# A change to a kernel

A Trainium2 kernel in raw Bass. Each change is traced through the code before it is run; then its result is given, and at the end why.

## The inputs

From the reference program:

~~~python
D_MODEL = 2048
BATCH = 1
SEQ = 256
DEPTH = 1
N_MIXERS = 2
N_HEADS = 16
HEAD_DIM = 128
N_KV_GROUPS = 4
HEADS_PER_GROUP = N_HEADS // N_KV_GROUPS
CMP_BLOCK = 32
CMP_STRIDE = 16
CMP_HIDDEN = 2 * HEAD_DIM
SEL_BLOCK = 64
SEL_TOPK = 16
WINDOW = 512
Q_BLOCK = 128
N_GATES = 3
KV_WIDTH = N_KV_GROUPS * HEAD_DIM
NSA_IN_COLS = N_HEADS * HEAD_DIM + 6 * KV_WIDTH + N_GATES * N_HEADS
REL_BUCKETS = 32
REL_MAX_DIST = 128
SSM_GROUP = 16
SSM_GROUPS = D_MODEL // SSM_GROUP
SSM_STATE = 64
D_FF = ((8 * D_MODEL + 2) // 3 + 255) // 256 * 256
N_NSA_LAYERS = (DEPTH + N_MIXERS - 1) // N_MIXERS
N_S5_LAYERS = DEPTH // N_MIXERS
RMS_EPS = 1e-6
NEG_INF = -1e30
FORCE_SCORE = 1e9
CHUNK = 64
MLSTM_HEADS = 8
MLSTM_WIDTH = D_MODEL
MLSTM_HEAD_DIM = MLSTM_WIDTH // MLSTM_HEADS
QK_CONV_WIDTH = 4
POOL_GROUPS = 4
POOL_WIDTH = D_MODEL // 2
POOL_GROUP_DIM = POOL_WIDTH // POOL_GROUPS
POOL_WINDOWS = (2, 4, 8, 16)
_drawn_inputs = setup_inputs
def setup_inputs(seed=0):
    out = dict(first_inputs(seed))
    for name, value in second_inputs(seed + 1).items():
        if name != "x":
            out[name + "_2"] = value
    return out
def setup_inputs(seed=0):
    import zlib
    import numpy as np
    out = dict(_drawn_inputs(seed))
    spreads = {}
    factors = {'mix_norm_g': 3.259,
     'cmp_pos_k': 7.917,
     'mlstm_i_bias_2': 64.0,
     'qk_conv_b_2': 8.0,
     'mlstm_norm_w_2': 3.088,
     'ffn_norm_g': 4.253,
     'cmp_pos_v': 2.715}
    for name, (base, spread) in spreads.items():
        noise = np.random.default_rng([zlib.crc32(name.encode()), seed]).standard_normal(out[name].shape)
        drawn = base * np.exp(spread * noise) if base else spread * noise
        out[name] = jnp.asarray(drawn.astype(out[name].dtype))
    for name, factor in factors.items():
        out[name] = (out[name] * factor).astype(out[name].dtype)
    return out
~~~

## The kernel

This version passes the check below. Parts that the changes do not touch are left out, as marked.

~~~python
import math
from contextlib import ExitStack, contextmanager
import numpy as np
import concourse.bass as bass
from concourse import mybir
F32 = mybir.dt.float32
F32R = mybir.dt.float32r
ACT = mybir.ActivationFunctionType
ALU = mybir.AluOpType
P = 128
S = 256
D = 2048
TT = S // P
KT = D // P
HEADS, GROUPS, DH = 16, 4, 128
HPG = HEADS // GROUPS
CB, CS = 32, 16
NC = (S - CB) // CS + 1
# ... lines 19 to 21 left out
CH = 2 * DH
# ... lines 23 to 27 left out
BLK, FT = 512, 4
HB, HT = BLK // 2, FT // 2
# ... lines 30 to 34 left out
NUP = FF // BLK
# ... lines 36 to 39 left out
C_VC = C_G1 + 1
C_Q = C_VC + 4 * NB
C_OUT = C_Q + 4 * NB
# ... lines 43 to 46 left out
C_WO = C_MG + 4 * NMG
CHUNKS = C_WO + 4 * NB
NARROW = (C_G1, C_ML + NB)
B_KV, B_G1, B_VC, B_Q = 0, 8, 9, 13
B_OUT = B_Q + 2 * GROUPS
B_UP = B_OUT + 6
B_DOWN = B_UP + 4 * NUP
B_ML = B_DOWN + 8
B_MG = B_ML + 1 + 4 * 12
# ... lines 56 to 61 stand in the diff
O_SEL, O_CMP, O_WIN = 0, TRI, TRI + 32
PCOLS = O_WIN + TRI
Q_CONV, K_CONV, N_W, P_SC, P_W = 0, 20, 40, 44, 46
P_BAND = P_W + TT * PG
CUR = P_BAND + TT * S
MIX, FFN, FINAL, PRE, POST = range(5)
WARM_UP = 14
ATT_SLOTS = 12
ML_LINKS = 32
def real(gi, n):
    return n < HPG and (not isinstance(gi, int) or gi * HPG + n >= 0)
class Pos:
    def __init__(self, base, i=0, n=0):
        if isinstance(i, int):
            base, i, n = base + i * n, 0, 0
        assert n % RING == 0
        self.base, self.i, self.n = base, i, n
    def at(self, j):
        return self.base + j if self.n == 0 else self.i * self.n + (self.base + j)
    def slot(self, j):
        return (self.base + j) % RING
    def lap(self, j):
        lap = (self.base + j) // RING
        return lap if self.n == 0 else self.i * (self.n // RING) + lap
    def exists(self, j):
        return self.n != 0 or self.base + j < CHUNKS
    def after_first_lap(self, j):
        return self.n != 0 or self.base + j >= RING
class Chain:
    def __init__(self, engine, done):
        self.engine, self.done, self.start, self.k, self.i, self.per = engine, done, 0, 0, 0, 0
    def link(self, instruction):
        self.k += 1
        instruction.then_inc(self.done, 1)
        base = self.start + self.k
        self.engine.wait_ge(self.done, base if isinstance(self.i, int) else self.i * self.per + base)
    @contextmanager
    def loop(self, start, end, per):
        self.start, self.k = self.start + self.k, 0
        with self.engine.Fori(start, end) as i:
            self.i, self.per = i, per
            self.start -= start * per
            yield i
            assert self.k == per, (self.k, per)
        self.start, self.k, self.i, self.per = self.start + end * per, 0, 0, 0
def program(nc, d):
    ctx = ExitStack()
    def sb(name, shape, dt=F32, scope=ctx):
        return scope.enter_context(nc.sbuf_tensor(name, shape, dt))
# ... lines 111 to 116 left out
    ident = sb("ident", [P, P])
    ones = sb("ones", [P, P])
# ... lines 119 to 121 left out
    sq = sb("sq", [P, FT, S])
    cross = sb("cross", [P, HT, S])
    rms = sb("rms", [P, 5, S + TT])
    rtmp = sb("rtmp", [P, S + TT])
    with ExitStack() as s1:
        k_all = sb("k_all", [P, GROUPS, KC + 2 * S], scope=s1)
        v_sw = sb("v_sw", [P, 2, TT, GROUPS * DH], scope=s1)
        bias = sb("bias", [P, HEADS, S + TT * NC], scope=s1)
        gate = sb("gate", [P, HEADS, 3, TT], scope=s1)
# ... lines 131 to 144 stand in the diff
        with ExitStack() as s1b:
            kv_c = sb("kv_c", [P, 2, GROUPS, S], scope=s1b)
            blk_in = sb("blk_in", [P, CB, GROUPS, NC], scope=s1b)
            blk_hl = sb("blk_hl", [P, 2, CB, LOW + GROUPS * NC], F32R, scope=s1b)
        with ExitStack() as s1c:
# ... lines 150 to 156 stand in the diff
            total = [sb(f"total{n}", [P, 3, TT], scope=s1c) for n in range(2)]
            share = [sb(f"share{n}", [P, 3, TT], scope=s1c) for n in range(2)]
    with ExitStack() as s2:
        f_lead = sb("f_lead", [P, 8], scope=s2)
        f_hl = sb("f_hl", [P, FKT, 2, S], F32R, scope=s2)
        f_a = sb("f_a", [P, FT, S], scope=s2)
        f_b = sb("f_b", [P, FT, S], scope=s2)
    with ExitStack() as s3:
        ya_lead = sb("ya_lead", [P, 8], scope=s3)
        ya_hl = sb("ya_hl", [P, KT, 2, S], F32R, scope=s3)
        yb_hl = sb("yb_hl", [P, 2 * len(POOLS), 2, S], F32R, scope=s3)
        with ExitStack() as s3a:
            cur = sb("cur", [P, CUR], scope=s3a)
            decay = sb("decay", [P, MH, TRI], scope=s3a)
# ... lines 171 to 174 left out
            vm = sb("vm", [P, TT, BLK], scope=s3a)
# ... lines 176 to 178 left out
            pm = sb("pm", [P, TRI], scope=s3a)
            pm_t = sb("pm_t", [P, TRI], scope=s3a)
# ... lines 181 to 197 left out
    causal = vm[:, 0, 0:TRI]
    tri = vm[:, 1, 0:P]
    g_row = vm[0:MH, 1, P:P + S]
    sets = [ctx.enter_context(nc.psum_tensor(f"set{n}", [P, 2 * BLK], F32)) for n in range(2)]
    m_01 = ctx.enter_context(nc.psum_tensor("misc01", [P, 2 * BLK], F32))
    m = [m_01[:, 0:BLK], m_01[:, BLK:2 * BLK]] + [ctx.enter_context(nc.psum_tensor(f"misc{n}", [P, BLK], F32)) for n in (2, 3)]
# ... lines 204 to 220 left out
    hid_ready, hid_done, hid_copied, kvc_sum, kvc_ready = sem("hid_ready"), sem("hid_done"), sem("hid_copied"), sem("kvc_sum"), sem("kvc_ready")
    vg_ready, bg_in = sem("vg_ready"), sem("bg_in")
    scores_done, masked, exps_done = sem("scores_done"), sem("masked"), sem("exps_done")
    share_ready, probs_ready = sem("share_ready"), sem("probs_ready")
    pt_done, pt_ready, o_done, o_ready = sem("pt_done"), sem("pt_ready"), sem("o_done"), sem("o_ready")
# ... lines 226 to 244 left out
    x_sq = [sq[:, :, :], q_t[:, :, :]] + [k_flat[:, n * FT * S:(n + 1) * FT * S].rearrange("p (a s) -> p a s", s=S) for n in range(2)]
    def sums(unit):
        both = sets[unit % 2][:, :].rearrange("p (f m s) -> p f m s", f=HT, m=2)
# ... lines 248 to 250 left out
    def rows(n, count=FT):
        return row(n).unsqueeze(1).to_broadcast([P, count, S])
# ... lines 253 to 256 left out
    def parts(at, j):
# ... lines 258 to 271 left out
    def _(sp):
# ... lines 273 to 288 left out
        with sp.Fori(2, CHUNKS // RING) as i:
# ... lines 290 to 300 left out
    def _(pool):
        own = Chain(pool, pool_own)
# ... lines 303 to 306 left out
        own.link(g.memset(ident[:, :], 0.0))
        g.affine_select(out=ident[:, :], in_=ident[:, :], compare_op=ALU.not_equal, fill=1.0, base=0,
                        pattern=[[-1, P]], channel_multiplier=1).then_inc(consts, 1)
        pool.wait_ge(chunks_done, 2)
        for dst, name in ((w2[:, :, :, :], "w2"), (pos[:, :, :], "pos"), (valid[:, :], "valid")):
# ... lines 312 to 320 left out
        g.memset(bias[:, :, S + near:S + NC], NEG)
        own.link(g.tensor_copy(bias[:, :, S + NC:S + 2 * NC], bias[:, :, CB - 1:S:CS]))
        def load_bias(gi):
            pool.dma_start(bias_g[:, :, :], bias[:, bass.ds(gi * HPG, HPG), :]).then_inc(bg_in, 16)
        def group(gi, first=False, last_group=False):
            for n in range(HPG):
                if n == 1:
                    if not first:
                        pool.wait_ge(o_done, gi * HPG)
                    for b in range(2):
                        g.tensor_copy(v_g[:, b, :, :], v_sw[:, b, :, bass.ds(gi * DH, DH)])
                    g.tensor_copy(v_cg[:, :], v_c[:, gi, :]).then_inc(vg_ready, 1)
                if n == HPG - 1 and not last_group:
                    pool.wait_ge(masked, gi * HPG + HPG)
# ... lines 335 to 350 stand in the diff
        for dst, name in ((sel, "sel"), (causal, "causal"), (tri, "tri"), (g_bias[:, :], "g_bias")):
            pool.dma_start(dst, d[name]).then_inc(decay_in, 16)
        pool.dma_start(cur[:, :], d["cur"][0]).then_inc(cur_in, 16)
        pool.wait_ge(decay_ready, MH // 2)
        g.tensor_copy(dec[:, :, :], decay[:, 0:2, :]).then_inc(dec_ready, 1)
        with pool.Fori(1, 4) as i:
            pool.wait_ge(cur_free, i)
            g.tensor_copy(dec[:, :, :], decay[:, bass.ds(i * 2, 2), :]).then_inc(dec_ready, 1)
            pool.dma_start(cur[:, :], d["cur"][i]).then_inc(cur_in, 16)
# ... lines 360 to 365 left out
    def _(act):
        own = Chain(act, act_own)
        a = nc.scalar.activation
        def split(at, j):
# ... lines 370 to 374 left out
            high, _, whole = parts(at, j)
            a(high, whole, ACT.Copy).then_inc(hi_ready, 1)
        def take_cross(done, unit, src, dst):
# ... lines 378 to 380 left out
            a(dst, src, ACT.Copy).then_inc(crossed, 1)
        def splits(at, count, extras=None, unit=None, the_set=0):
            for j in range(count):
# ... lines 384 to 386 left out
                if extras and j in extras:
                    extras[j]()
            if unit is not None:
                take_cross(at.at(count), unit + 1, sums(the_set + 1)[1], cross[:, :, :])
        def operand(kt, n):
            gain = gain2[:, kt] if n is None else gains[:, n, kt]
            a(x_hl[:, kt, 0, :], h[:, kt, :], ACT.Copy, scale=gain).then_inc(xh_ready, 1)
# ... lines 394 to 401 left out
        def operands(n):
            act.wait_ge(x_in[n], 16)
            for kt in range(4 * n, 4 * n + 4):
                operand(bass.ds(kt, 1), MIX)
        start = Pos(C_KV)
        act.wait_ge(ones_ready, 1)
        a(stat[:, 0, 0:1], ones[:, 0:1], ACT.Copy)
        act.wait_ge(gains_in, 16)
        act.wait_ge(x_in[0], 16)
        operand(bass.ds(0, 1), MIX)
        operand(bass.ds(1, 1), MIX)
        act.wait_ge(raw_ready[0], 16)
        a(w_hl[0][:, 0, 0:BLK], raw[0][:, 0:BLK], ACT.Copy).then_inc(hi_half, 1)
        operand(bass.ds(2, 1), MIX)
        operand(bass.ds(3, 1), MIX)
        a(w_hl[0][:, 0, BLK:], raw[0][:, BLK:], ACT.Copy).then_inc(hi_ready, 1)
# ... lines 418 to 426 left out
        splits(Pos(C_KV + NB), NB, {3: lambda: root(MIX, 1)}, B_KV + 2)
        for n in range(2):
            def blk_high(n=n):
                act.wait_ge(blk_in_ready, 2 * n + 2)
                a(blk_hl[:, n, :, 0:GROUPS * NC], blk_in[:, :, :, :].rearrange("p l g c -> p l (g c)"),
                  ACT.Copy).then_inc(blk_h_ready, 1)
# ... lines 433 to 436 left out
        def hidden_gelu(n):
            act.wait_ge(taken, B_VC + 2 * n + 2)
# ... lines 439 to 441 left out
        for n in range(2):
            splits(Pos(C_VC + 2 * n * NB), 2 * NB, {2: lambda: hidden_gelu(0)} if n else {1: gate_sigmoid})
            take_cross(C_VC + 2 * (n + 1) * NB, B_VC + 2 * n, m[3 - n][LOW:LOW + GROUPS * NC, 0:CH],
                       cross[0:GROUPS * NC, 0, :])
        def exps(gi, n):
            act.wait_ge(masked, gi * HPG + (n + 1))
            pr = prob[n % 2]
            for b, t, lo, w in ((1, 0, O_SEL, P), (1, 1, O_SEL + P, S), (0, 0, O_CMP, NC),
                                (0, 1, O_CMP + 16, NC), (2, 0, O_WIN, P), (2, 1, O_WIN + P, S)):
                last = a(pr[:, lo:lo + w], pr[:, lo:lo + w], ACT.Exp, bias=ntop[:, b, t:t + 1],
                         accum_out=total[n % 2][:, b, t:t + 1])
            last.then_inc(exps_done, 1)
        def take_pt(gi, n):
            act.wait_ge(pt_done, gi * HPG + (n + 1))
# ... lines 456 to 464 stand in the diff
                if real(gi, n - 2):
                    take_pt(gi, n - 2)
                if real(gi, n - 1):
                    exps(gi, n - 1)
        def attentions(gi, slots=NB):
            return {s: lambda s=s: attention(gi, s) for s in range(slots)}
        splits(Pos(C_Q), NB, {0: lambda: hidden_gelu(1)}, B_Q, B_Q)
        splits(Pos(C_Q + NB), NB, attentions(0), B_Q + 2, B_Q)
        with act.Fori(1, GROUPS - 1) as gi:
            splits(Pos(C_Q + NB, gi, NB), NB, attentions(gi), gi * 2 + (B_Q + 2), B_Q)
# ... lines 475 to 484 left out
        def up(i, first):
# ... lines 486 to 490 left out
            a(f_hl[:, bass.ds(i * FT, FT), 0, :], f_b[:, :, :], ACT.Copy).then_inc(fh_ready, 1)
        up(0, True)
        with act.Fori(1, NUP) as i:
# ... lines 494 to 509 left out
        def ya_high(i):
            act.wait_ge(ya_made, i + 1)
            a(ya_hl[:, bass.ds(i * FT, FT), 0, :], hn, ACT.Copy).then_inc(yah_ready, 1)
        def mlstm(i, first):
# ... lines 514 to 526 left out
            def yb_high():
                act.wait_ge(yb_made, i + 1)
                a(yb_hl[:, bass.ds(i * 2, 2), 0, :], t2[:, 2:4, :], ACT.Copy).then_inc(ybh_ready, 1)
# ... lines 530 to 546 left out
            def take_pmt(n):
                act.wait_ge(mpt_done, i * 2 + (n + 1))
                a(pm_t[:, :], m[1][:, 0:TRI], ACT.Copy).then_inc(mpt_ready, 1)
# ... lines 550 to 561 left out
        with act.Fori(1, 4) as i:
            mlstm(i, False)
        def merge(i, extras=None):
            splits(Pos(C_MG, i, NMG), NB, extras, i * 8 + B_MG, B_MG)
# ... lines 566 to 573 left out
            a(m_hl[:, bass.ds(i * FT, FT), 0, :], m_t[:, :, :], ACT.Copy).then_inc(mh2_ready, 1)
        merge(0, {0: lambda: zg_sigmoid(3), 2: lambda: ya_high(3)})
        with act.Fori(1, 4) as i:
            merge(i)
        def scale_y(n):
            act.wait_ge(taken, B_WO + 2 * n + 2)
            for kt in range(n * FT, (n + 1) * FT):
                last = a(y_t[:, kt, :], out_t[:, kt, :], ACT.Copy, scale=gains[:, POST, kt:kt + 1])
# ... lines 582 to 595 left out
    def _(dve):
        own = Chain(dve, dve_own)
        v = nc.vector
        tt, stt = v.tensor_tensor, v.scalar_tensor_tensor
        def split(at, j):
# ... lines 601 to 603 left out
            high, low, whole = parts(at, j)
            tt(low, whole, high.bitcast(F32), ALU.subtract).then_inc(lo_ready, 1)
        def splits(at, count, extras=None, urgent=None, half=None):
            for j in range(count):
# ... lines 608 to 613 left out
                if extras and j in extras:
                    extras[j]()
# ... lines 616 to 623 left out
        def operand(kt, n, count):
            gain = gain2[:, kt] if n is None else gains[:, n, kt]
            dve.wait_ge(xh_ready, count)
            stt(x_hl[:, kt, 1, :], h[:, kt, :], gain, x_hl[:, kt, 0, :].bitcast(F32),
                ALU.mult, ALU.subtract).then_inc(x_ready, 1)
        def variance(count, bank=0, width=S + TT):
# ... lines 630 to 632 left out
        v.memset(ones[:, :], 1.0).then_inc(ones_ready, 1)
        def operands(kts):
            for kt in kts:
                operand(bass.ds(kt, 1), MIX, kt + 1)
# ... lines 637 to 640 left out
        tt(w_hl[0][:, 1, 0:BLK], raw[0][:, 0:BLK], w_hl[0][:, 0, 0:BLK].bitcast(F32), ALU.subtract)
        operands(range(2, 4))
        dve.wait_ge(hi_ready, 1)
        tt(w_hl[0][:, 1, BLK:], raw[0][:, BLK:], w_hl[0][:, 0, BLK:].bitcast(F32), ALU.subtract).then_inc(lo_ready, 1)
# ... lines 645 to 666 left out
        def take_block(at, unit, the_set, no_cross, dst, norm, scale=None, free=None, **steps):
            low, high = halves(dst)
            def take_low():
                if free:
                    dve.wait_ge(*free)
                take(unit, the_set, no_cross, low, norm, scale)
            splits(at, NB, half=take_low, **steps)
            take(unit + 1, the_set + 1, no_cross, high, norm, scale)
        def take_tokens(number, dsts, norm, width=BLK):
# ... lines 676 to 691 left out
        def norm_values():
            dve.wait_ge(rms_ready, 1)
            dve.wait_ge(taken, B_KV + 2)
            own.link(tt(kv_c[:, 0, :, :], kv_c[:, 0, :, :], rows(MIX), ALU.mult))
# ... lines 696 to 699 left out
        def first_normed():
            norm_values()
            take(B_KV + 2, B_KV + 2, 0, low_rows, MIX)
        splits(Pos(C_KV + NB), NB, {2: lambda: variance(1)}, half=first_normed)
        take(B_KV + 3, B_KV + 3, 0, high_rows, MIX)
        v.memset(blk_hl[:, :, :, GROUPS * NC:LOW].bitcast(F32), 0.0)
        for n in range(2):
            def blk_input(n=n):
# ... lines 708 to 710 left out
                for half in range(2):
                    src = kv_c[:, n, :, :].rearrange("p g (c l) -> p l g c", l=CS)[:, :, :, half:half + NC]
                    tt(blk_in[:, half * CS:(half + 1) * CS, :, :], src,
                       pos[:, n, half * CS:(half + 1) * CS].unsqueeze(2).unsqueeze(3)
                       .to_broadcast([P, CS, GROUPS, NC]), ALU.add).then_inc(blk_in_ready, 1)
            def blk_low(n=n):
                dve.wait_ge(blk_h_ready, n + 1)
                tt(blk_hl[:, n, :, LOW:], blk_in[:, :, :, :].rearrange("p l g c -> p l (g c)"),
                   blk_hl[:, n, :, 0:GROUPS * NC].bitcast(F32), ALU.subtract).then_inc(blk_ready, 1)
            def take_keys(half, n=n):
# ... lines 721 to 726 left out
                tt(dst, dst, rows(MIX, HT).rearrange(split_in_two, t=TT), ALU.mult).then_inc(taken, 1)
# ... lines 728 to 733 left out
        tt(g_sig[:, ::-1], g_sig[:, ::-1], rms[0:3 * HEADS, MIX, 0:S], ALU.mult).then_inc(taken, 1)
        def gates_out():
# ... lines 736 to 738 left out
                                     m[0][:, t * 48:(t + 1) * 48].rearrange("p (b h) -> p h b", b=3))
            own.link(last)
            tt(gate[:, :, 0, :], gate[:, :, 0, :], valid[:, :].unsqueeze(1).to_broadcast([P, HEADS, TT]),
               ALU.mult).then_inc(gates_ready, 1)
        for n in range(2):
            splits(Pos(C_VC + 2 * n * NB), 2 * NB, None if n else {8: gates_out})
            take_tokens(B_VC + n, [v_sw[:, n, t, :] for t in range(TT)], MIX)
            dve.wait_ge(crossed, B_G1 + 2 + n)
            own.link(tt(hid_in[:, n, :], m[3 - n][0:GROUPS * NC, 0:CH], cross[0:GROUPS * NC, 0, :], ALU.add))
# ... lines 748 to 759 stand in the diff
                dve.wait_ge(bg_in, gi * 16 + 16)
            dve.wait_ge(scores_done, head + 1)
            if not (isinstance(gi, int) and gi * HPG + n < 2):
                dve.wait_ge(pt_done, head - 1)
            pr = prob[n % 2]
            pair = "p (t c) -> p t c"
            pr_c = pr[:, O_CMP:O_CMP + 32].rearrange(pair, t=TT)[:, :, 0:NC]
            for t in range(TT):
                c = (1 - t) * K1
                tt(pr_c[:, t, :], m[0][:, c:c + NC], bias_g[:, n, S + t * NC:S + (t + 1) * NC], ALU.add)
# ... lines 770 to 772 left out
            for b, t, out, src, add in (
                    (1, 0, pr[:, O_SEL:O_SEL + P], m[0][:, K1 + KC:K1 + KC + P], early),
                    (1, 1, pr[:, O_SEL + P:O_SEL + TRI].rearrange(in_two, t=TT), whole[:, :, KC:KC + P], late),
                    (2, 0, pr[:, O_WIN:O_WIN + P], m[1][:, K1:K1 + P], early),
                    (2, 1, pr[:, O_WIN + P:O_WIN + TRI].rearrange(in_two, t=TT), whole[:, :, KC + P:K1], late)):
# ... lines 778 to 780 left out
            last = v.tensor_reduce(top[:, 0, :], pr_c, mybir.AxisListType.X, ALU.max)
            own.link(last)
            v.tensor_scalar(flat(ntop[:, :, :]), flat(top[:, :, :]), -1.0, None, ALU.mult).then_inc(masked, 1)
        def make_share(gi, n):
            head = gi * HPG + n
# ... lines 786 to 789 left out
            if not (isinstance(gi, int) and gi * HPG + n < 2):
                dve.wait_ge(probs_ready, head - 1)
            tt(share[n % 2][:, :, :], total[n % 2][:, :, :],
               gate[:, bass.ds(head, 1), :, :].rearrange("p a b t -> p (a b) t"), ALU.mult).then_inc(share_ready, 1)
        def take_head(gi, n):
            head = gi * HPG + n
            dve.wait_ge(o_done, head + 1)
# ... lines 797 to 799 left out
            low = o_hl[:, bass.ds(head, 1), 1, :].rearrange("p a (t s) -> p (a t) s", t=TT)
            own.link(v.tensor_copy(high, src))
            tt(low, src, high.bitcast(F32), ALU.subtract).then_inc(o_ready, 1)
        def heads_out(gi, slots=NB):
            return {2 * n: lambda n=n: take_head(gi, n - 3) for n in range((slots + 1) // 2) if real(gi, n - 3)}
        def softmax_step(gi, n):
            if real(gi, n - 1):
                make_share(gi, n - 1)
            if real(gi, n):
                mask_scores(gi, n)
# ... lines 810 to 816 stand in the diff
            take_block(Pos(C_Q + NB, gi, NB), gi * 2 + (B_Q + 2), B_Q, NO_CROSS_Q, q_t[:, :, ::-1], MIX, q_scale,
                       extras=heads_out(gi), urgent=softmaxes(gi))
        def add_to_h(number, kts):
            own.link(tt(h[:, kts, :], sums(number)[0], h[:, kts, :], ALU.add))
            tt(h[:, kts, :], sums(number)[1], h[:, kts, :], ALU.add).then_inc(taken, 1)
        def out_operands(n, count):
            dve.wait_ge(taken, count)
            for f in range(FT):
                operand(bass.ds(n * FT + f, 1), FFN, n * FT + (KT + f + 1))
        def out_block(n):
# ... lines 827 to 843 left out
        def up(i, first):
# ... lines 845 to 851 left out
            else:
                take_block(Pos(C_UP, i, 2 * NB), i * 4 + B_UP, B_UP, NO_CROSS_UP, f_a, FFN)
# ... lines 854 to 856 left out
            take_block(Pos(C_UP + NB, i, 2 * NB), i * 4 + (B_UP + 2), B_UP, NO_CROSS_UP, f_b, FFN, extras={1: gated})
# ... lines 858 to 861 left out
            tt(f_hl[:, kts, 1, :], f_b[:, :, :], f_hl[:, kts, 0, :].bitcast(F32), ALU.subtract).then_inc(f_ready, 1)
        up(0, True)
        with own.loop(1, NUP, 5) as i:
# ... lines 865 to 887 left out
        def ya_low(i):
            dve.wait_ge(yah_ready, i + 1)
            kts = bass.ds(i * FT, FT)
            tt(ya_hl[:, kts, 1, :], hn, ya_hl[:, kts, 0, :].bitcast(F32), ALU.subtract).then_inc(ya_ready, 1)
        def mlstm(i, first):
# ... lines 893 to 919 left out
            def gate_inputs():
                dve.wait_ge(gt_done, 1)
                dve.wait_ge(decay_in, 64)
                own.link(tt(g_pre[:, :, :], m[3][:, 0:TT * 2 * MH].rearrange("p (t h) -> p t h", t=TT),
                            g_bias[:, :].unsqueeze(1).to_broadcast([P, TT, 2 * MH]), ALU.add))
                forget = g_pre[:, :, MH:2 * MH]
                stt(g_t[:, 0, :, :], forget, -1.0, forget, ALU.mult, ALU.min).then_inc(g2_pre, 1)
            def log_forget():
                dve.wait_ge(g2_log, 1)
                stt(g_t[:, 0, :, :], g_pre[:, :, MH:2 * MH], 0.0, g_t[:, 1, :, :], ALU.min, ALU.subtract).then_inc(g2_f, 1)
            def cumulated():
# ... lines 931 to 933 left out
                tt(g_t[:, 2, :, :], g_pre[:, :, 0:MH], sums, ALU.subtract).then_inc(g_ready, 1)
# ... lines 935 to 937 left out
            def arguments(pair):
                dve.wait_ge(g_bc_done, 1)
                for k in (2 * pair, 2 * pair + 1):
                    src = m[pair][:, (k % 2) * S:(k % 2) * S + S]
                    for t in range(TT):
                        part = slice(t * P, (t + 1) * P + t * P)
# ... lines 944 to 946 left out
                if pair == MH // 2 - 1:
                    own.link(last)
                    for t in range(TT):
                        last = stt(emm[:, t, :], g_max[:, :, t], -1.0, g_t[:, 1, t, :], ALU.mult, ALU.subtract)
# ... lines 951 to 963 left out
            def yb_low():
                dve.wait_ge(ybh_ready, i + 1)
                kts = bass.ds(i * 2, 2)
                tt(yb_hl[:, kts, 1, :], t2[:, 2:4, :], yb_hl[:, kts, 0, :].bitcast(F32), ALU.subtract).then_inc(yb_ready, 1)
# ... lines 968 to 988 left out
            if first:
                extras = {0: z_silu, 1: gate_inputs, 2: take_pooled, 3: log_forget, 4: together(take_mixed, cumulated),
                          6: together(yb_low, row_copy)}
            else:
                extras = {0: z_silu, 2: take_pooled, 4: take_mixed, 6: yb_low}
# ... lines 994 to 997 left out
            if first:
                args = [lambda k=k: arguments(k) for k in range(MH // 2)]
                extras = taps | {4: args[0], 5: together(q_silu, args[1]), 6: args[2], 7: args[3]}
            else:
                extras = taps | {5: q_silu}
            take_block(*ml_block(i, 2), ml_set(i, 2), NO_CROSS_ML, cq[:, :, 3:S + 3], PRE, free=(conv_ready, i * 2 + 1),
                       extras=extras)
# ... lines 1005 to 1052 left out
            take_block(*ml_block(i, 4), ml_set(i, 4), NO_CROSS_ML, t1, PRE,
                       extras={2: lambda: head_probs(0), 5: lambda: head_out(0), 6: lambda: head_probs(1)})
# ... lines 1055 to 1066 left out
        def merge(i, extras=None):
            take_block(Pos(C_MG, i, NMG), i * 8 + B_MG, B_MG, NO_CROSS_ML, m_a, PRE, extras=extras)
            take_block(Pos(C_MG + NB, i, NMG), i * 8 + (B_MG + 2), B_MG, NO_CROSS_ML, m_b, PRE)
            def gated(number, dst, half):
                low, high = halves(m_t)[half], halves(dst)[half]
                own.link(summed(low, i * 8 + (number + half), number + half, NO_CROSS_ML))
                tt(high, low, high, ALU.mult).then_inc(taken, 1)
# ... lines 1074 to 1084 left out
            tt(m_hl[:, kts, 1, :], m_t[:, :, :], m_hl[:, kts, 0, :].bitcast(F32), ALU.subtract).then_inc(m_ready, 1)
# ... lines 1086 to 1107 left out
    def _(pe):
        mm = nc.tensor.matmul
# ... lines 1110 to 1127 left out
        def block_tokens(at, j, out, hl, kts, first):
            pe.wait_ge(lo_ready, at.at(j) + 1)
            w = w_hl[at.slot(j)]
            for k, kt in enumerate(kts):
                for t in range(TT):
# ... lines 1133 to 1137 left out
                    last = mm(o, hl[:, kt, 1, x], w[:, 0, c], start=False, stop=True, skip_group_check=True)
            return last
        def unit_features(at, j, out, hl, kts, first, low_first):
            w = w_hl[at.slot(j)]
            tiles = [(k, kt, f) for k, kt in enumerate(kts) for f in range(HT)]
            def high():
                for k, kt, f in tiles:
                    c = slice(k * HB + f * P, k * HB + (f + 1) * P)
                    last = mm(out[:, f * 2 * S:(f + 1) * 2 * S], w[:, 0, c], hl[:, kt, :, :], start=first and k == 0, stop=low_first,
                              skip_group_check=True)
                return last
            def low():
                pe.wait_ge(lo_ready, at.at(j) + 1)
                for k, kt, f in tiles:
                    c = slice(k * HB + f * P, k * HB + (f + 1) * P)
                    last = mm(out[:, f * 2 * S + S:(f + 1) * 2 * S], w[:, 1, c], hl[:, kt, 0, :], start=False,
                              stop=not low_first, skip_group_check=True)
                return last
            if low_first:
                low()
                return high()
            high()
            return low()
        def unit_tokens(at, j, out, hl, kts, first, low_first):
# ... lines 1162 to 1164 left out
            def high():
                for k, kt, t in tiles:
                    last = mm(out[:, t * 2 * HB:(t + 1) * 2 * HB], hl[:, kt, 0, t * P:(t + 1) * P], w[:, :, k * HB:(k + 1) * HB],
                              start=first and k == 0, stop=low_first, skip_group_check=True)
                return last
            def low():
                for k, kt, t in tiles:
                    last = mm(out[:, t * 2 * HB + HB:(t + 1) * 2 * HB], hl[:, kt, 1, t * P:(t + 1) * P],
                              w[:, 0, k * HB:(k + 1) * HB], start=False, stop=not low_first, skip_group_check=True)
                return last
            if low_first:
                low()
                return high()
            high()
            return low()
# ... lines 1180 to 1184 left out
        def unit(at, j0, number, the_set, n, ready, hl, emit, steps, first_wait=None):
            if first_wait is not None:
                pe.wait_ge(taken, first_wait)
            else:
                await_set(number)
            for j in range(n):
# ... lines 1191 to 1193 left out
                if steps and j0 + j in steps:
                    steps[j0 + j]()
        def gemm(at, number, the_set, n=NB, ready=None, hl=x_hl, emit=(unit_features, unit_features), steps=None,
                 first_wait=None):
            for half in range(2):
                unit(at, half * (n // 2), number + half, the_set + half, n // 2, ready if half == 0 else None, hl,
                     emit[half], steps, first_wait if half == 0 else None)
        def narrow(at, out):
            pe.wait_ge(lo_ready, at.at(0) + 1)
            w = w_hl[at.slot(0)][:, :, :].rearrange("p a c -> p (a c)")
            for kt in range(KT):
                last = mm(out[:, 0:2 * S], w[:, kt * 2 * LOW:(kt + 1) * 2 * LOW], x_hl[:, kt, :, :], start=kt == 0, stop=kt == KT - 1,
                          skip_group_check=True)
# ... lines 1207 to 1210 left out
        for _ in range(WARM_UP):
            mm(m[3][:, 0:P], ones[:, :], ones[:, :], start=True, stop=True)
        def relative():
            pe.wait_ge(rel_in, 32)
            pe.wait_ge(consts, 1)
            mm(m[3][0:HEADS, :], rel[:, :], ohd[:, :], start=True, stop=True).then_inc(rel_done, 1)
        def stats(k, bank, count):
            pe.wait_ge(stats_ready, count)
            mm(m[bank][:, 0:S], ones[:, :], stat[:, k, :], start=True, stop=True)
            for t in range(TT):
                last = mm(m[bank][:, S + t:S + t + 1], stat[:, k, t * P:(t + 1) * P], ones[:, 0:1], start=True, stop=True)
            last.then_inc(stats_sum, 1)
        def first_chunk(j):
# ... lines 1224 to 1226 left out
            for k, kt, f in tiles:
# ... lines 1228 to 1233 left out
                c = slice(k * HB + f * P, k * HB + (f + 1) * P)
                mm(out[:, f * 2 * S:(f + 1) * 2 * S], w[:, 0, c], x_hl[:, kt, :, :], start=kt == 0, stop=False, skip_group_check=True)
            pe.wait_ge(lo_ready, j + 1)
            for k, kt, f in tiles:
                c = slice(k * HB + f * P, k * HB + (f + 1) * P)
                last = mm(out[:, f * 2 * S + S:(f + 1) * 2 * S], w[:, 1, c], x_hl[:, kt, 0, :], start=False, stop=True,
                          skip_group_check=True)
# ... lines 1241 to 1245 left out
        for n in range(1, 4):
            gemm(Pos(C_KV + n * NB), B_KV + 2 * n, B_KV, steps={1: lambda: stats(0, 0, 1)} if n == 1 else None)
        await_set(B_G1)
        narrow(Pos(C_G1), sets[B_G1 % 2])
        def gates():
            pe.wait_ge(gates_sig, 1)
            for t in range(TT):
                last = nc.tensor.transpose(m[0][:, t * 48:(t + 1) * 48], g_sig[:, (1 - t) * P:(2 - t) * P],
                                           ident[0:3 * HEADS, 0:3 * HEADS])
            last.then_inc(gates_done, 1)
        def compression(at, j, out, n, kts):
            pe.wait_ge(lo_ready, at.at(j) + 1)
            w = w_hl[at.slot(j)]
            for k, kt in enumerate(kts):
                last = mm(out, blk_hl[:, n, kt, :], w[:, :, k * CH:(k + 1) * CH], start=kt == 0, stop=kt == CB - 1,
                          skip_group_check=True)
            last.then_inc(chunks_done, 1)
        for n in range(2):
# ... lines 1264 to 1266 left out
            for j in range(NB):
                chunk(at, 2 * j, None, lambda: block_tokens(at, 2 * j, sets[(B_VC + n) % 2], x_hl, (2 * j, 2 * j + 1), j == 0))
                compression(at, 2 * j + 1, m[3 - n][0:LOW + GROUPS * NC, :], n, range(4 * j, 4 * j + 4))
                if n == 0 and j == 3:
                    gates()
        def hidden():
            pe.wait_ge(hid_ready, 2)
            for n in range(2):
                for f in range(2):
                    o = (n * 2 + f) * GROUPS * NC
                    last = nc.tensor.transpose(m[2][:, o:o + GROUPS * NC], hid_in[:, n, f * P:(f + 1) * P],
                                               ident[0:GROUPS * NC, 0:GROUPS * NC])
            last.then_inc(hid_done, 1)
        def compressed():
# ... lines 1281 to 1290 stand in the diff
            if n == 0:
                pe.wait_ge(taken, gi * 2 + (B_Q + 2))
            if real(gi, n - 1):
                pe.wait_ge(masked, gi * HPG + n)
            if real(gi, n - 3):
                pe.wait_ge(o_ready, gi * HPG + (n - 2))
            q0, q1 = q_t[:, n, P:S], q_t[:, n, 0:P]
            keys = k_all[:, bass.ds(gi, 1), :].rearrange("p a k -> p (a k)")
            mm(m[0][:, 0:K1], q1, keys[:, 0:K1], start=True, stop=True)
            mm(m[0][:, K1:K1 + KC + P], q0, keys[:, 0:KC + P], start=True, stop=True)
            mm(m[1][:, KC:K1], q1, keys[:, K1:K1 + S], start=True, stop=True)
            mm(m[1][:, K1:K1 + P], q0, keys[:, KC + P:K1], start=True, stop=True).then_inc(scores_done, 1)
        def transposes(gi, n):
            pe.wait_ge(probs_ready, gi * HPG + (n + 1))
            if real(gi, n - 1):
                pe.wait_ge(pt_ready, gi * HPG + n)
            pr = prob[n % 2]
            tr = nc.tensor.transpose
# ... lines 1309 to 1316 stand in the diff
            pe.wait_ge(pt_ready, gi * HPG + (n + 1))
            if n + 2 < HPG:
                pe.wait_ge(masked, gi * HPG + (n + 3))
            if real(gi, n - 1):
                pe.wait_ge(o_ready, gi * HPG + n)
# ... lines 1322 to 1328 stand in the diff
                if n < HPG:
                    scores(gi, n)
            else:
                if real(gi, n - 2):
                    values(gi, n - 2)
                if real(gi, n - 1):
# ... lines 1335 to 1341 stand in the diff
        def heads_ready(kt):
            return (o_ready, kt + 1)
        await_set(B_OUT)
        at, slot = Pos(C_OUT), 0
        for block_no, j0, count in ((0, 0, 6), (1, 0, 6), (0, 6, 2), (1, 6, 2)):
            for j in range(j0, j0 + count):
                kts = (2 * j, 2 * j + 1)
                if (block_no, j) == (1, 0):
                    await_set(B_OUT + 1)
# ... lines 1351 to 1355 left out
        for n in (2, 3):
            gemm(Pos(C_OUT, n, NB), B_OUT + 2 * n - 2, B_OUT, hl=o_hl)
        def up(i, first):
            gemm(Pos(C_UP, i, 2 * NB), i * 4 + B_UP, B_UP, ready=operand_ready(KT) if first else None,
                 steps={3: lambda: stats(0, 0, 5)} if first else None)
            gemm(Pos(C_UP + NB, i, 2 * NB), i * 4 + (B_UP + 2), B_UP)
        up(0, True)
        with pe.Fori(1, NUP) as i:
            up(i, False)
        with pe.Fori(0, 2) as i:
            for b in range(2):
                gemm(Pos(C_DOWN + b * ND, i, 2 * ND), i * 4 + (B_DOWN + 2 * b), B_DOWN, n=ND, hl=f_hl,
                     ready=(lambda kt: (f_ready, kt // FT + 1)) if b == 0 else None)
        def mlstm(i, first):
# ... lines 1370 to 1373 left out
            gemm(at, number, ml_set(i, 0), emit=(unit_tokens, unit_features),
                 ready=operand_ready(2 * KT) if first else None, steps={5: norms} if first else None)
# ... lines 1376 to 1378 left out
            def gate_inputs():
                pe.wait_ge(taken, B_ML + 3)
                for t in range(TT):
                    last = nc.tensor.transpose(m[3][:, t * 2 * MH:(t + 1) * 2 * MH], g_fm[:, t * P:(t + 1) * P],
                                               ident[0:2 * MH, 0:2 * MH])
                last.then_inc(gt_done, 1)
            def pooled():
# ... lines 1386 to 1389 left out
                for c in range(2):
                    for s in range(TT):
                        last = mm(m[0][:, c * S + s * P:(c + 1) * S], t1[:, s, c * P:(c + 1) * P],
                                  cur[:, P_BAND + s * (S + P):P_BAND + (s + 1) * S], start=s == 0, stop=s == 1)
                last.then_inc(pool_done, 1)
            def mixed():
# ... lines 1396 to 1398 left out
                for o in range(2):
                    for c in range(2):
                        w = P_W + c * PG + o * P
                        last = mm(m[1][:, o * S:(o + 1) * S], cur[:, w:w + P], t2[:, c, :], start=c == 0, stop=c == 1)
                last.then_inc(mix_done, 1)
            def forget_sums():
                pe.wait_ge(g2_f, 1)
                mm(m[3][:, 0:MH], tri, g_t[:, 0, 0, :], start=True, stop=True)
                mm(m[3][:, MH:2 * MH], ones[:, :], g_t[:, 0, 0, :], start=True, stop=False)
                mm(m[3][:, MH:2 * MH], tri, g_t[:, 0, 1, :], start=False, stop=True).then_inc(f_done, 1)
            def g_rows():
                pe.wait_ge(g_ready, 1)
                for t in range(TT):
                    last = nc.tensor.transpose(m[2][0:MH, t * P:(t + 1) * P], g_t[:, 2, t, :], ident[:, :])
                last.then_inc(g_row_done, 1)
            def g_broadcast():
                pe.wait_ge(g_row_ready, 1)
                pe.wait_ge(yb_made, 1)
                for k in range(MH):
                    last = mm(m[k // 2][:, (k % 2) * S:(k % 2 + 1) * S], sel[:, k * P:(k + 1) * P], g_row,
                              start=True, stop=True)
                last.then_inc(g_bc_done, 1)
            gemm(ml_block(i, 1)[0], ml_block(i, 1)[1], ml_set(i, 1),
                 steps={1: pooled, 3: mixed} | ({0: gate_inputs, 4: forget_sums, 5: g_rows} if first else {}))
            gemm(ml_block(i, 2)[0], ml_block(i, 2)[1], ml_set(i, 2), steps={0: g_broadcast} if first else None)
            gemm(ml_block(i, 3)[0], ml_block(i, 3)[1], ml_set(i, 3), emit=(unit_tokens, unit_tokens))
            def head_scores(n):
# ... lines 1426 to 1432 left out
                for t in range(TT):
                    for k in range(2):
                        last = mm(m[0][:, t * P:(t + 1) * P + t * P], qm[:, 2 * n + k, t * P:(t + 1) * P],
                                  km[:, 2 * n + k, 0:(t + 1) * P], start=k == 0, stop=k == 1)
                last.then_inc(ms_done, 1)
            def head_transposes(n):
# ... lines 1439 to 1441 left out
                for k in range(3):
                    last = nc.tensor.transpose(m[1][:, k * P:(k + 1) * P], pm[:, k * P:(k + 1) * P], ident[:, :])
                last.then_inc(mpt_done, 1)
            def head_values(n):
# ... lines 1446 to 1450 left out
                for f in range(2):
                    c = n * MD + f * P
                    mm(m[2][:, f * S:(f + 1) * S], vm[:, 0, c:c + P], pm_t[:, 0:S], start=True, stop=False)
                    last = mm(m[2][:, f * S + P:(f + 1) * S], vm[:, 1, c:c + P], pm_t[:, S:TRI], start=False, stop=True)
                last.then_inc(mh_done, 1)
            def head_squares(n):
# ... lines 1457 to 1459 left out
                mm(m[3][:, 0:S], ones[:, :], t2[:, 2 * n, :], start=True, stop=True).then_inc(mn_done, 1)
            gemm(ml_block(i, 4)[0], ml_block(i, 4)[1], ml_set(i, 4),
                 steps={1: lambda: head_scores(0), 3: lambda: head_transposes(0), 4: lambda: head_values(0),
                        5: lambda: head_scores(1), 7: lambda: head_transposes(1)})
            gemm(ml_block(i, 5)[0], ml_block(i, 5)[1], ml_set(i, 5),
                 steps={1: lambda: head_values(1), 2: lambda: head_squares(0), 5: lambda: head_squares(1)})
# ... lines 1466 to 1468 left out
        with pe.Fori(0, 4) as i:
            gemm(Pos(C_MG, i, NMG), i * 8 + B_MG, B_MG)
            gemm(Pos(C_MG + NB, i, NMG), i * 8 + (B_MG + 2), B_MG)
            gemm(Pos(C_MG + 2 * NB, i, NMG), i * 8 + (B_MG + 4), B_MG, hl=ya_hl,
                 ready=lambda kt: (ya_ready, kt // FT + 1))
            gemm(Pos(C_MG + 3 * NB, i, NMG), i * 8 + (B_MG + 6), B_MG, n=NB // 2, hl=yb_hl,
                 ready=lambda kt: (yb_ready, kt // 2 + 1))
        with pe.Fori(0, 2) as i:
            for b in range(2):
                gemm(Pos(C_WO + b * NB, i, 2 * NB), i * 4 + (B_WO + 2 * b), B_WO, hl=m_hl,
                     ready=(lambda kt: (m_ready, kt // FT + 1)) if b == 0 else None)
        pe.wait_ge(stats_ready, 16)
        mm(m[0][:, 0:S], ones[:, :], stat[:, 0, :], start=True, stop=False)
# ... lines 1482 to 1492 left out
def shape_constants():
# ... lines 1494 to 1510 left out
    for n, w in enumerate(POOLS):
        for t_ in range(S):
            lo = max(t_ + 1 - w, 0)
# ... lines 1514 to 1523 left out
def lay_out(a):
# ... lines 1525 to 1548 left out
    w2 = a["w_in_2"][0]
    at = 0
# ... lines 1551 to 1598 left out
~~~

## The check

Each version is built for the chip and then run in the instruction-level simulator with its race detector on. The run must end, and the outputs must be finite and agree with the reference within bounds. A version can fail by a data race, a semaphore race, a deadlock, NaN or inf, wrong values, a read of memory that it has not written, or a refusal by the build. The simulator fills memory that was never written with NaN and refuses most reads of bytes that still belong to an earlier tile.

## Change 1, to the kernel above

~~~diff
--- before.py
+++ after.py
@@ -56,6 +56,8 @@
 B_WO = B_MG + 4 * 8
 NO_CROSS_Q, NO_CROSS_UP, NO_CROSS_ML = 2, 8, 16
 LOW = 64
+PART, PARTS, HALF_ROWS = 16, 3, 64
+STACK = HALF_ROWS + PARTS * PART
 TRI = P + S
 KC = 16
 K1 = KC + S
@@ -131,14 +133,14 @@
         g_sig = sb("g_sig", [3 * HEADS, S], scope=s1)
         q_t = sb("q_t", [P, HPG, S], scope=s1)
         v_g = sb("v_g", [P, 2, TT, DH], scope=s1)
-        v_c = sb("v_c", [NC, GROUPS, DH], scope=s1)
-        v_cg = sb("v_cg", [NC, DH], scope=s1)
+        v_c = sb("v_c", [STACK, GROUPS, DH], F32R, scope=s1)
+        v_cg = sb("v_cg", [STACK, DH], F32R, scope=s1)
         w2 = sb("w2", [P, 2, 2, DH], scope=s1)
         pos = sb("pos", [P, 2, CB], scope=s1)
         valid = sb("valid", [P, TT], scope=s1)
         rel = sb("rel", [BUCKETS + 1, HEADS], scope=s1)
         hid_in = sb("hid_in", [GROUPS * NC, 2, CH], scope=s1)
-        hid = sb("hid", [P, 2, 2, GROUPS * NC], scope=s1)
+        hid = sb("hid", [P, 2, GROUPS * NC], scope=s1)
         with ExitStack() as s1a:
             ohd = sb("ohd", [BUCKETS + 1, 2 * S], scope=s1a)
             u_row = sb("u_row", [HEADS, 2 * S], scope=s1a)
@@ -150,7 +152,9 @@
             o_hl = sb("o_hl", [P, HEADS, 2, S], F32R, scope=s1c)
             prob = [sb(f"prob{n}", [P, PCOLS], scope=s1c) for n in range(2)]
             prob_t = sb("prob_t", [P, 2, TRI], scope=s1c)
-            prob_ct = sb("prob_ct", [NC, S], scope=s1c)
+            prob_hl = sb("prob_hl", [P, P], scope=s1c)
+            prob_ct = sb("prob_ct", [STACK, P], F32R, scope=s1c)
+            hid_v = [prob[f][:, 0:GROUPS * STACK] for f in range(2)]
             bias_g = sb("bias_g", [P, HPG, S + TT * NC], scope=s1c)
             top = sb("top", [P, 3, TT], scope=s1c)
             ntop = sb("ntop", [P, 3, TT], scope=s1c)
@@ -335,16 +339,27 @@
                     load_bias(gi + 1)
                 pool.wait_ge(share_ready, gi * HPG + (n + 1))
                 pr, sh = prob[n % 2], share[n % 2]
-                for b, t, lo, w in ((1, 0, O_SEL, P), (1, 1, O_SEL + P, S), (0, 0, O_CMP, NC),
-                                    (0, 1, O_CMP + 16, NC), (2, 0, O_WIN, P), (2, 1, O_WIN + P, S)):
-                    last = g.tensor_tensor(pr[:, lo:lo + w], pr[:, lo:lo + w],
-                                           sh[:, b, t:t + 1].to_broadcast([P, w]), ALU.mult)
-                last.then_inc(probs_ready, 1)
+                def shared(b, t, lo, w):
+                    return g.tensor_tensor(pr[:, lo:lo + w], pr[:, lo:lo + w], sh[:, b, t:t + 1].to_broadcast([P, w]), ALU.mult)
+                pr_c = pr[:, O_CMP:O_CMP + 2 * PART].rearrange("p (t k) -> p t k", t=TT)[:, :, 0:NC]
+                parts = prob_hl[:, :].rearrange("p (t c k) -> p t c k", t=TT, c=HALF_ROWS // PART)[:, :, :, 0:NC]
+                shared(0, 0, O_CMP, NC)
+                shared(0, 1, O_CMP + PART, NC)
+                own.link(shared(1, 0, O_SEL, P))
+                if real(gi, n - 1):
+                    pool.wait_ge(pt_done, gi * HPG + n)
+                for c in (0, 2):
+                    g.tensor_tensor(parts[:, :, c, :].bitcast(F32R), pr_c, ones[:, 0:TT * NC].rearrange("p (t k) -> p t k", t=TT), ALU.mult)
+                own.link(shared(1, 1, O_SEL + P, S))
+                g.tensor_tensor(parts[:, :, 1, :].bitcast(F32R), pr_c, parts[:, :, 0, :], ALU.subtract)
+                shared(2, 0, O_WIN, P)
+                shared(2, 1, O_WIN + P, S).then_inc(probs_ready, 1)
         pool.wait_ge(taken, B_Q)
         pool.wait_ge(kvc_ready, 1)
         load_bias(0)
+        own.link(g.memset(prob_hl[:, :], 0.0))
         group(0, first=True)
-        with pool.Fori(1, GROUPS - 1) as gi:
+        with own.loop(1, GROUPS - 1, 2 * HPG) as gi:
             group(gi)
         group(GROUPS - 1, last_group=True)
         pool.wait_ge(chunks_done, C_ML)
@@ -456,9 +471,8 @@
             if real(gi, n - 1):
                 act.wait_ge(o_done, gi * HPG + n)
             a(prob_t[:, 0, :], m[2][:, 0:TRI], ACT.Copy)
-            a(prob_ct[:, 0:P], m[2][0:NC, TRI:BLK], ACT.Copy)
-            a(prob_t[:, 1, :], m[3][:, 0:TRI], ACT.Copy)
-            a(prob_ct[:, P:S], m[3][0:NC, TRI:BLK], ACT.Copy).then_inc(pt_ready, 1)
+            a(prob_ct[:, :], m[2][0:STACK, TRI:BLK], ACT.Copy)
+            a(prob_t[:, 1, :], m[3][:, 0:TRI], ACT.Copy).then_inc(pt_ready, 1)
         def attention(gi, slot):
             n = slot // 2
             if slot % 2 == 0:
@@ -748,12 +762,26 @@
             tt(hid_in[:, n, :], m[3 - n][0:GROUPS * NC, CH:2 * CH], hid_in[:, n, :], ALU.add).then_inc(taken, 1)
         def hidden():
             dve.wait_ge(hid_done, 1)
-            v.tensor_copy(hid[:, :, :, :].rearrange("p n f c -> p (n f c)"),
-                          m[2][:, 0:4 * GROUPS * NC]).then_inc(hid_copied, 1)
+            for f in range(2):
+                cleared = v.memset(hid_v[f], 0.0)
+            own.link(cleared)
+            for f in range(2):
+                o = (2 + f) * GROUPS * NC
+                for t in range(TT):
+                    rows_v = hid_v[f].rearrange("p (g r) -> p g r", g=GROUPS)[:, :, t * HALF_ROWS:t * HALF_ROWS + PARTS * PART]
+                    v.tensor_copy(rows_v.rearrange("p g (c k) -> p g c k", c=PARTS)[:, :, :, 0:NC],
+                                  m[2][:, o:o + GROUPS * NC].rearrange("p (g k) -> p g k", g=GROUPS).unsqueeze(2)
+                                  .to_broadcast([P, GROUPS, PARTS, NC]))
+            v.tensor_copy(hid[:, :, :].rearrange("p f c -> p (f c)"), m[2][:, 0:2 * GROUPS * NC]).then_inc(hid_copied, 1)
         def compressed():
             dve.wait_ge(kvc_sum, 1)
             v.tensor_copy(k_all[:, :, 0:NC], m[0][:, 0:GROUPS * NC].rearrange("p (g c) -> p g c", g=GROUPS))
-            v.tensor_copy(v_c[:, :, :].rearrange("p g d -> p (g d)"), m[1][0:NC, :]).then_inc(kvc_ready, 1)
+            v_all = v_c[:, :, :].rearrange("p g d -> p (g d)")
+            own.link(v.tensor_copy(v_all, m[1][0:STACK, :]))
+            for t in range(TT):
+                low = slice(t * HALF_ROWS + 2 * PART, t * HALF_ROWS + 3 * PART)
+                last = tt(v_all[low, :], m[1][low, :], v_all[low, :], ALU.subtract)
+            last.then_inc(kvc_ready, 1)
         def mask_scores(gi, n):
             head = gi * HPG + n
             if n == 0:
@@ -810,7 +838,7 @@
         def softmaxes(gi, slots=NB):
             return {2 * n + 1: lambda n=n: softmax_step(gi, n) for n in range(slots // 2)}
         q_scale = DH ** -0.5
-        take_block(Pos(C_Q), B_Q, B_Q, NO_CROSS_Q, q_t[:, :, ::-1], MIX, q_scale, extras={3: hidden, 5: compressed})
+        take_block(Pos(C_Q), B_Q, B_Q, NO_CROSS_Q, q_t[:, :, ::-1], MIX, q_scale, extras={3: hidden, 6: compressed})
         take_block(Pos(C_Q + NB), B_Q + 2, B_Q, NO_CROSS_Q, q_t[:, :, ::-1], MIX, q_scale,
                    extras=heads_out(0), urgent=softmaxes(0))
         with own.loop(1, GROUPS - 1, 4 * HPG + 2) as gi:
@@ -1281,10 +1309,10 @@
             pe.wait_ge(hid_copied, 1)
             pe.wait_ge(small_in, 48)
             for f in range(2):
-                mm(m[0][:, 0:GROUPS * NC], w2[:, 0, f, :], hid[:, 0, f, :], start=f == 0, stop=f == 1)
+                mm(m[0][:, 0:GROUPS * NC], w2[:, 0, f, :], hid[:, f, :], start=f == 0, stop=f == 1)
             for gr in range(GROUPS):
                 for f in range(2):
-                    last = mm(m[1][0:NC, gr * DH:(gr + 1) * DH], hid[:, 1, f, gr * NC:(gr + 1) * NC], w2[:, 1, f, :],
+                    last = mm(m[1][0:STACK, gr * DH:(gr + 1) * DH], hid_v[f][:, gr * STACK:(gr + 1) * STACK], w2[:, 1, f, :],
                               start=f == 0, stop=f == 1)
             last.then_inc(kvc_sum, 1)
         def scores(gi, n):
@@ -1309,8 +1337,7 @@
             for b, o in ((2, O_SEL), (3, O_WIN)):
                 for k in range(3):
                     tr(m[b][:, k * P:(k + 1) * P], pr[:, o + k * P:o + (k + 1) * P], ident[:, :])
-            tr(m[2][0:NC, TRI:BLK], pr[:, O_CMP:O_CMP + NC], ident[:, :])
-            tr(m[3][0:NC, TRI:BLK], pr[:, O_CMP + 16:O_CMP + 16 + NC], ident[:, :]).then_inc(pt_done, 1)
+            tr(m[2][0:STACK, TRI:BLK], prob_hl[:, 0:STACK], ident[:, :]).then_inc(pt_done, 1)
         def values(gi, n):
             if n == 0:
                 pe.wait_ge(vg_ready, gi + 1)
@@ -1322,7 +1349,11 @@
             for b in range(2):
                 mm(m[1][:, 0:S], v_g[:, b, 0, :], prob_t[:, b, 0:S], start=b == 0, stop=False)
                 mm(m[1][:, P:S], v_g[:, b, 1, :], prob_t[:, b, S:TRI], start=False, stop=False)
-            mm(m[1][:, 0:S], v_cg[:, :], prob_ct[:, :], start=False, stop=True).then_inc(o_done, 1)
+            for t in range(TT):
+                rows_t = slice(t * HALF_ROWS, t * HALF_ROWS + PARTS * PART)
+                last = mm(m[1][:, t * P:(t + 1) * P], v_cg[rows_t, :], prob_ct[rows_t, :], start=False, stop=t == 1,
+                          skip_group_check=True)
+            last.then_inc(o_done, 1)
         def attention(gi, slot):
             n = slot // 2
             if slot % 2 == 0:
@@ -1335,7 +1366,7 @@
                     transposes(gi, n - 1)
         def attentions(gi, slots=NB):
             return {s: lambda s=s: attention(gi, s) for s in range(slots)}
-        gemm(Pos(C_Q), B_Q, B_Q, steps={2: hidden, 4: compressed}, first_wait=B_VC + 1)
+        gemm(Pos(C_Q), B_Q, B_Q, steps={2: hidden, 5: compressed}, first_wait=B_VC + 1)
         gemm(Pos(C_Q + NB), B_Q + 2, B_Q, steps=attentions(0))
         with pe.Fori(1, GROUPS - 1) as gi:
             gemm(Pos(C_Q + NB, gi, NB), gi * 2 + (B_Q + 2), B_Q, steps=attentions(gi))
~~~

### Trace

1. The hunks, in order.
- Constants: PART=16, PARTS=3, HALF_ROWS=64, STACK=112.
- `v_c`, `v_cg` grow to 112 partitions, F32R; `hid` keeps keys only.
- New `prob_hl` [128,128] F32; `prob_ct` [112,128] F32R; `hid_v[f]` aliases `prob[f][:, 0:448]`.
- Pool `group`: reordered multiplies, two `own.link` per head, wait on `pt_done`, writes into `prob_hl`, memset of `prob_hl`, `own.loop`.
- ACT `take_pt`: one copy into `prob_ct` from `m[2][0:112, 384:512]`; `pt_ready` moves to the `m[3]` copy.
- DVE `hidden`: memset and broadcast copies into `hid_v`; `compressed`: copy and subtract on `v_c`.
- DVE extras: `compressed` 5→6.
- PE `compressed`: output `m[1][0:112]`, stationary `hid_v`.
- PE `transposes`: one transpose of `prob_hl`.
- PE `values`: two matmuls on rows 0:48 and 64:112.
- PE steps: `compressed` 4→5.

2. Shapes. NC=(256−32)//16+1=15, TRI=384, O_CMP=384, PCOLS=416+384=800, so 448 columns fit in `prob[f]`. `rows_v` for t=1 spans 64:112 of 112. `parts` is [128,2,4,15]. The transpose input [128,112] gives [112,128], matching `m[2][0:112,384:512]`. Every shape agrees. Space growth is about 512 B for `prob_hl` less 512 B for `prob_ct` and 480 B for `hid`.

3. First writes. `prob_hl` is zeroed whole by the linked memset, so column 15 of each part and columns 48:64 are zero. `hid_v` is zeroed under `own.link(cleared)`, so `m[1][0:112]` is fully written by PE, with zero rows in the gaps. `v_all` is copied whole, `v_cg` whole, `prob_ct` whole. No NaN is left to read.

4. Aliasing of scope s1c with s1b. Could `hid_v` or `prob_hl` overlay `blk_hl`, `blk_in` or `kv_c` while still read? DVE `hidden` waits `hid_done`, incremented by a PE transpose that follows all `compression` matmuls; the Trainium skill (TensorE: Matmul & The Clock Gate) states matmuls end in program order. The DVE and ACT uses of `blk_in` precede `blk_ready`, which compression needs; that wait is in lines left out. The pool memset follows `kvc_ready`, later still. Closed on the printed chain.

5. `hid_v` against `prob`. PE reads `hid_v` before `kvc_sum`; DVE `compressed` waits `kvc_sum` and `mask_scores` writes `prob` afterwards on DVE. The `hid_v` copies precede the `hid` copy carrying `hid_copied` on the same in-order queue, and PE waits on it. Ordered.

6. Moved steps. PE `hidden` at j=2, DVE `hidden` at 3, PE `compressed` after chunk 5, DVE `compressed` at 6. The chunk indices of this `gemm` run from 0 to 7, NB=8. PE step 5 waits `hid_copied` from DVE j=3, which needs `hid_done` from PE j=2. DVE extra 6 waits `kvc_sum` from PE step 5, which needs `lo_ready` 5, already given. DVE `take_low` for the first unit needs PE chunks 0..3. No cycle forms.

7. DVE `compressed`. `low` is 32:48 for t=0 and 96:112 for t=1, both quadrant starts. One input is PSUM, one SBUF, same partitions. The copy is linked before the subtract reads `v_all`. `v_all[low, :]` is read as F32R with no `.bitcast(F32)`, whereas other splits read `high.bitcast(F32)`. The Trainium skill does not say whether a VectorE F32R input is refused. The printed pool line `g.tensor_copy(v_cg[:, :], v_c[:, gi, :])` also now reads and writes F32R on GpSimd. This stays an open build risk, not a finding.

8. Pool chain counts. Two links per head, HPG=4, gives 8 = `2 * HPG` per trip, so the loop assertion holds. If k links precede the loop, trip i=1 waits start+1..start+8 after `start -= 1*8` plus `i*8`; trip 2 continues; exit sets start to original +16. Consistent.

9. Pool read-after-write. `shared(0,0)`, `shared(0,1)` write `pr_c`; link on `shared(1,0)` completes before the part writes read it. Parts 0 and 2 are written, then link on `shared(1,1)`, then part 1 reads part 0. Each core works its own 16 partitions throughout. Part 1 precedes the instruction carrying `probs_ready`. The memset is linked before head 0. Closed.

10. `prob_hl` is single-buffered. Head h writes need the transpose of head h−1 done: `pt_done >= gi*HPG+n` = h, given by head h−1. Head 0: `real(0,-1)` false, no wait. Head 4 (gi=1 register, n=0): waits 4. Head 15 (gi=3): waits 15. Could it deadlock? PE `transposes(h−1)` needs `probs_ready>=h`, given by pool's previous head, and `pt_ready>=h−1`. In slot order PE runs `values(gi,n-2)` before `transposes(gi,n-1)`. For head 1: pool at n=1 increments `vg_ready` first, then waits `pt_done>=1`; PE transposes(0) in slot 3, where values(−1) is not real. For head 3: pool waits `masked>=4`, `pt_done>=3`; PE slot 7 runs values(1), needing `masked>=4` from scores(3) in slot 6, then transposes(2). For head 4: transposes(3) runs in slot 1 of the next block after values(2), independent of pool. For head 5: pool waits `o_done>=4` (slot 3 values(3)), then transposes(4) follows. All met.

11. `pt_done` now sits on the `m[2]` transpose, last in PE order, covering `m[3]`. ACT: `pt_ready` on the last copy. `prob_ct` overwrite waits `o_done>=h`. DVE's `pt_done>=head−1` still covers PE reads of `pr`; pool reads of `pr_c` precede `probs_ready`, hence `pt_done`. Closed.

12. Arithmetic. Probability rows: high, low, high; value rows: high, high, low. The sum is ph·vh+pl·vh+ph·vl, dropping only low·low. Row t*64+c*16+k matches in `prob_hl` columns and `hid_v` columns. The PE transpose reads `prob_hl` as F32; values already rounded stay so on the ACT copy. Correct values follow.

13. The two final matmuls in `values`. t=0: operands on partitions 0:48, output `m[1][:,0:128]`. t=1: operands on partitions 64:112, output `m[1][:,128:256]`. The Trainium skill (TensorE) states the row tile follows the operands' start partition, so these are row tiles 0 and 64 with K=48, which run concurrently. `m[1]` is `m_01[:,512:1024]`, a single 2 KiB bank, and both outputs cover all 128 partitions, so every quadrant. No wait stands between the two `mm` calls; `o_done` is only on the last. The Trainium skill (PSUM — Partial Sum Buffer) states that two TensorE writes from different row tiles of one tiling mode into one bank and quadrant collide, and that software must synchronise them. The old single matmul started at partition 0. This pair occurs on every head, first at head 0.

14. Weighing. The F32R operands in step 7 and on GpSimd could draw a build refusal, which would come first, but no printed rule shows it. The row-tile pair of step 13 is certain on every schedule and is a PSUM bank conflict. Counts, first writes and values close otherwise. The forecast is a bank conflict reported at head 0 in `values`, with build refusal second and a pass possible if the detector does not model row tiles.

Verdict before the run: it fails with a data race (chance of passing: 30 in 100).

### Result

The version failed with a data race.

~~~text
PsumBankConflict: PSUM bank conflict (core 0): PE WRITE(misc01) and the earlier PE WRITE(misc01) both use PSUM bank 5, partitions 0-31, and nothing orders them: the earlier instruction is PE instruction #1066 and engine PE is only synchronized with PE instructions through #1045. PSUM collision: two Tensor Engine matmuls from different row tiles (stationary operands at SBUF partitions 0 and 64, tiling mode 64x128) write the same PSUM bank quadrant (partitions 0-127 and 0-127) without ordering. The PE array runs different row tiles of one tiling mode concurrently; on trn2 this is NRT error 1004 (PSUM_COLLISION) at 4 or more fp32 columns per matmul and silently wrong sums at 1-2 columns.
Prior Instruction I-6798 :  PE Matmult out=[dt.float32@misc01_set+512:[[1024, 128], [1, 128]]] in=[dt.float32r@prob_ct_set:[[128, 48], [1, 128]], dt.float32r@v_cg_set:[[128, 48], [1, 128]]] start_tensor_calc=False stop_tensor_calc=False tile_size=(64, 128) tile_position=(0, 0) 
Current Instruction I-6799 :  PE Matmult out=[dt.float32@misc01_set+640:[[1024, 128], [1, 128]]] in=[dt.float32r@prob_ct_set+8192:[[128, 48], [1, 128]], dt.float32r@v_cg_set+8192:[[128, 48], [1, 128]]] start_tensor_calc=False stop_tensor_calc=True tile_size=(64, 128) tile_position=(64, 0)  update:S[o_done]++1
~~~

## Trying a fix

Step 13 found this fault: I-6798 and I-6799 are the t=0 and t=1 `mm` calls in `values`, row tiles 0 and 64, both writing bank 5. A PE completion count and wait between them supplies the missing order while keeping the stacked operands.

~~~diff
--- before.py
+++ after.py
@@ -228,4 +228,5 @@
     share_ready, probs_ready = sem("share_ready"), sem("probs_ready")
     pt_done, pt_ready, o_done, o_ready = sem("pt_done"), sem("pt_ready"), sem("o_done"), sem("o_ready")
+    values_half = sem("values_half")
     up_sig, up_prod, fh_ready, f_ready = sem("up_sig"), sem("up_prod"), sem("fh_ready"), sem("f_ready")
     cur_in, cur_free, decay_in = sem("cur_in"), sem("cur_free"), sem("decay_in")
@@ -1354,4 +1355,7 @@
                 last = mm(m[1][:, t * P:(t + 1) * P], v_cg[rows_t, :], prob_ct[rows_t, :], start=False, stop=t == 1,
                           skip_group_check=True)
+                if t == 0:
+                    last.then_inc(values_half, 1)
+                    pe.wait_ge(values_half, gi * HPG + (n + 1))
             last.then_inc(o_done, 1)
         def attention(gi, slot):
~~~

The t=0 matmul of each head raises the new semaphore once, so head h waits for h+1 before the t=1 matmul. The next head's t=0 already follows `o_ready`, which needs `o_done`. The wait depends only on an earlier PE instruction, so no cycle arises. Risks are one more semaphore, and a later fault in the F32R path or in the `prob_hl` handshakes that this conflict hid. Chance of passing: 82 in 100.

The patched version stopped with an error in the simulator.

~~~text
RuntimeError: Attempt to read from psum tensor misc01 but that data is in the middle of an accumulation group. 
~~~

### A second try, on top of the first

The bank conflict no longer shows: the wait cured it, and a second fault that it hid now shows. The message says that `misc01` is read in the middle of an accumulation group, and names no instruction. In `values` the group on `m[1]` opens with `start=b == 0` over columns 0:256. Change 1 replaced its full-width `stop=True` by two calls with `skip_group_check=True`: t=0 on 0:128 with `stop=False`, and t=1 on 128:256 with `stop=True`. So no call ends the group over columns 0:128, and the closing call, unlike the opening one, is a skipped one. The reader is likely the copy in `take_head`. The repair needs a full-width closing matmul outside the skip, so the b=1 matmul on 0:256 moves last and carries `o_done`. Both row-tile matmuls precede it, each followed by its wait.

~~~diff
--- before.py
+++ after.py
@@ -1348,15 +1348,13 @@
             if real(gi, n - 1):
                 pe.wait_ge(o_ready, gi * HPG + n)
+            mm(m[1][:, 0:S], v_g[:, 0, 0, :], prob_t[:, 0, 0:S], start=True, stop=False)
             for b in range(2):
-                mm(m[1][:, 0:S], v_g[:, b, 0, :], prob_t[:, b, 0:S], start=b == 0, stop=False)
                 mm(m[1][:, P:S], v_g[:, b, 1, :], prob_t[:, b, S:TRI], start=False, stop=False)
             for t in range(TT):
                 rows_t = slice(t * HALF_ROWS, t * HALF_ROWS + PARTS * PART)
-                last = mm(m[1][:, t * P:(t + 1) * P], v_cg[rows_t, :], prob_ct[rows_t, :], start=False, stop=t == 1,
-                          skip_group_check=True)
-                if t == 0:
-                    last.then_inc(values_half, 1)
-                    pe.wait_ge(values_half, gi * HPG + (n + 1))
-            last.then_inc(o_done, 1)
+                mm(m[1][:, t * P:(t + 1) * P], v_cg[rows_t, :], prob_ct[rows_t, :], start=False, stop=False,
+                   skip_group_check=True).then_inc(values_half, 1)
+                pe.wait_ge(values_half, gi * (2 * HPG) + (2 * n + t + 1))
+            mm(m[1][:, 0:S], v_g[:, 1, 0, :], prob_t[:, 1, 0:S], start=False, stop=True).then_inc(o_done, 1)
         def attention(gi, slot):
             n = slot // 2
~~~

The group now opens and closes over the same 256 columns, as before change 1, with the same terms summed. The semaphore rises twice per head, so head h waits for 2h+1 and 2h+2; the second wait also separates row tile 64 from the closing matmul. The operands were ready before the group began, so no new cycle arises. A later fault in the F32R path or in the values remains possible. Chance of passing: 82 in 100.

The patched version passed the check.

The runs confirm that both faults are gone, though the patched version was not run on a chip. It cures the bank conflict, keeps the stacked operands and gives up the overlap of the two row tiles. "The repair needs a full-width closing matmul" is too strong: `head_values` passes with `stop=True` on half its columns. Naming `take_head` guessed at left-out lines. No run tested the second wait or the reordering alone. The second wait may be more than the rule asks: the message speaks of different row tiles of one tiling mode, and the closing matmul takes all 128 rows.

## Why change 1 failed

The Trainium skill (PSUM — Partial Sum Buffer) decides the first fault: TensorE writes from different row tiles of one tiling mode must not meet unsynchronised in one bank and quadrant. In the kernel before the change a single matmul from partition 0 added the compressed part, so there was no second row tile.

A chip would report this fault too: at 128 fp32 columns per matmul, that page gives error 1004.

The second fault is one of the simulator's bookkeeping. It refuses a read of an accumulation group that it still holds open, so a group opened without `skip_group_check` is safely ended by a matmul that is not skipped either. The runs do not tell the skipped closing call from the unended columns 0:128, but that `head_values` passes points to the skip. The same page says that `last_mm` has no observable effect on hardware, and that hardware allows a synchronised read in mid-group. The reordering of the second try therefore only satisfies the check; a chip does not need it.

The trace in hindsight. Step 13 decided the first fault, by the right cause. No step looked at the `start` and `stop` flags of the new matmuls, so step 14's list of possible outcomes lacked the open accumulation group that stood behind the conflict.

Step 10 is too broad in "independent of pool": `transposes` of head 3 waits for `probs_ready` from the pool's head 3, and is independent only of its head 4, so the conclusion of no deadlock stands.

The build doubt of step 7 is settled: F32R operands on VectorE and GpSimd were accepted, and the patched version keeps them. The doubt of step 14 is settled too: the detector models row tiles. Steps 4 and 6 rested on left-out lines (the `blk_ready` wait, parts of DVE's `splits`).

To carry over. When one matmul is split into several whose operands start at different partitions (here 0 and 64), check whether their outputs share a PSUM bank and quadrant. Disjoint columns and program order do not separate row tiles of one tiling mode. Then check which call now ends the accumulation group that the old matmul ended.
